# A change to a kernel

A Trainium2 kernel in Tile. Each change is traced through the code before it is run; then its result is given, and at the end why.

## The inputs

From the reference program:

~~~python
D_MODEL = 2048
BATCH = 1
SEQ = 512
DEPTH = 1
N_MIXERS = 2
GRID_W = 64
NA_HEADS = 16
NA_HEAD_DIM = D_MODEL // NA_HEADS
WIN_H = 8
WIN_W = 16
ML_PROJ_FACTOR = 2
ML_INNER = ML_PROJ_FACTOR * D_MODEL
ML_HEADS = 4
ML_HEAD_DIM = ML_INNER // ML_HEADS
ML_QKV_BLOCK = 4
ML_CONV_K = 4
ML_CHUNK = 64
MLP_HIDDEN = 4 * D_MODEL
RMS_EPS = 1e-6
LN_EPS = 1e-5
kernel_name = 'hybrid_natten_mlstm_encoder'
_drawn_inputs = setup_inputs
def setup_inputs(seed: int = 0) -> dict:
    key = jax.random.key(seed)
    ks = iter(jax.random.split(key, 32))
    nrm = lambda shape, s: jax.random.normal(next(ks), shape, jnp.float32) * s
    n_a = (DEPTH + N_MIXERS - 1) // N_MIXERS
    n_m = DEPTH // N_MIXERS
    D, I, NH = D_MODEL, ML_INNER, ML_HEADS
    f_bias = jnp.tile(jnp.linspace(3.0, 6.0, NH, dtype=jnp.float32), 2)
    return {
        'x': nrm((BATCH, SEQ, D), 1.0),
        'norm_mix': 1.0 + nrm((DEPTH, D), 0.02),
        'norm_mlp': 1.0 + nrm((DEPTH, D), 0.02),
        'na_w_qkv': nrm((n_a, D, 3 * D), D ** -0.5),
        'na_q_gain': 1.0 + nrm((n_a, NA_HEAD_DIM), 0.02),
        'na_k_gain': 1.0 + nrm((n_a, NA_HEAD_DIM), 0.02),
        'na_rel_bias': nrm((n_a, NA_HEADS, 2 * WIN_H - 1, 2 * WIN_W - 1), 0.1),
        'na_w_o': nrm((n_a, D, D), D ** -0.5),
        'ml_w_up': nrm((n_m, D, 2 * I), D ** -0.5),
        'ml_conv_w': nrm((n_m, ML_CONV_K, I), ML_CONV_K ** -0.5),
        'ml_conv_b': nrm((n_m, I), 0.02),
        'ml_w_q': nrm((n_m, I // ML_QKV_BLOCK, ML_QKV_BLOCK, ML_QKV_BLOCK), ML_QKV_BLOCK ** -0.5),
        'ml_w_k': nrm((n_m, I // ML_QKV_BLOCK, ML_QKV_BLOCK, ML_QKV_BLOCK), ML_QKV_BLOCK ** -0.5),
        'ml_w_v': nrm((n_m, I // ML_QKV_BLOCK, ML_QKV_BLOCK, ML_QKV_BLOCK), ML_QKV_BLOCK ** -0.5),
        'ml_w_ig': nrm((n_m, 3 * I, 2 * NH), (3 * I) ** -0.5),
        'ml_b_ig': nrm((n_m, 2 * NH), 0.1),
        'ml_w_fg': nrm((n_m, 3 * I, 2 * NH), (3 * I) ** -0.5),
        'ml_b_fg': f_bias[None, :] + nrm((n_m, 2 * NH), 0.1),
        'ml_out_norm': 1.0 + nrm((n_m, I), 0.02),
        'ml_skip': 1.0 + nrm((n_m, I), 0.02),
        'ml_w_down': nrm((n_m, I, D), I ** -0.5),
        'mlp_w1': nrm((DEPTH, D, MLP_HIDDEN), D ** -0.5),
        'mlp_w2': nrm((DEPTH, MLP_HIDDEN, D), MLP_HIDDEN ** -0.5),
    }
def setup_inputs(seed=0):
    import zlib
    import numpy as np
    out = dict(_drawn_inputs(seed))
    spreads = {}
    factors = {'norm_mix': 8.0,
     'norm_mlp': 8.889,
     'na_q_gain': 8.0,
     'na_k_gain': 8.0,
     'na_rel_bias': 3.809}
    for name, (base, spread) in spreads.items():
        noise = np.random.default_rng([zlib.crc32(name.encode()), seed]).standard_normal(out[name].shape)
        drawn = base * np.exp(spread * noise) if base else spread * noise
        out[name] = __import__('jax').numpy.asarray(drawn.astype(out[name].dtype))
    for name, factor in factors.items():
        out[name] = (out[name] * factor).astype(out[name].dtype)
    return out
~~~

## The kernel

This version passes the check below.

~~~python
from contextlib import ExitStack
import numpy as np
import concourse.bass as bass
import concourse.tile as tile
from concourse import mybir
from concourse.masks import make_identity
from concourse._compat import with_exitstack
F32 = mybir.dt.float32
F32R = mybir.dt.float32r
AF = mybir.ActivationFunctionType
ALU = mybir.AluOpType
AX = mybir.AxisListType
P = 128
T = 512
D = 2048
KT = D // P
ROWS, COLS = 8, 64
HEADS = 16
WIN_W = 16
HID = 8192
NCH = HID // D
QB = 4
NG = D // T
EPS = 1e-6
SCALE = float(P) ** -0.5
NEG = -3.0e38
KEYS = ((0, 3), (0, 1), (1, 2), (2, 3))
REACH = ((0, 1), (1, 2), (2, 3), (3, 0))
SPAN = ((0, 192, 64), (64, 320, 0), (192, 448, 0), (320, 512, 0))
class Unit:
    def __init__(self, name, src, act, done, kind):
        self.name, self.src, self.act, self.done, self.kind = name, src, act, done, kind
        self.n = KT // 4 if kind == "narrow" else KT
        self.raw, self.parts, self.ps = {}, {}, None
        self.load, self.before, self.after, self.lag = None, None, None, 0
@with_exitstack
def natten_mlp_kernel(ctx, tc, x_t, gains, w_qkv, bias, w_o, w1, w2, out_t):
    nc = tc.nc
    const = ctx.enter_context(tc.tile_pool(name="const", bufs=1))
    act = ctx.enter_context(tc.tile_pool(name="act", bufs=KT))
    res = ctx.enter_context(tc.tile_pool(name="res", bufs=KT))
    work = ctx.enter_context(tc.tile_pool(name="work", bufs=32))
    raw = ctx.enter_context(tc.tile_pool(name="raw", bufs=5))
    hl = ctx.enter_context(tc.tile_pool(name="hl", bufs=4))
    small = ctx.enter_context(tc.tile_pool(name="small", bufs=8))
    psum = ctx.enter_context(tc.tile_pool(name="psum", bufs=8, space=bass.MemoryType.PSUM))
    def wtile(name, dt=F32):
        return work.tile([P, T], dt, tag="w", name=name)
    def bank(name):
        return psum.tile([P, T], F32, tag="b", name=name)
    def ttile(name):
        return small.tile([P, T], F32, tag="t", name=name, bufs=2)
    def pair(in_act, name):
        if in_act:
            return (act.tile([P, T], F32R, tag="h", name=f"{name}h"), act.tile([P, T], F32R, tag="l", name=f"{name}l"))
        return wtile(f"{name}h", F32R), wtile(f"{name}l", F32R)
    def split(src, name, in_act=False, gain=None):
        h, l = pair(in_act, name)
        if gain is None:
            nc.scalar.activation(h, src, AF.Copy)
            nc.vector.tensor_tensor(out=l, in0=src, in1=h.bitcast(F32), op=ALU.subtract)
        else:
            nc.scalar.activation(h, src, AF.Copy, scale=gain)
            nc.vector.scalar_tensor_tensor(out=l, in0=src, scalar=gain, in1=h.bitcast(F32),
                                           op0=ALU.mult, op1=ALU.subtract)
        return h, l
    gain = const.tile([P, 2 * KT + 2], F32, name="gain")
    nc.scalar.dma_start(out=gain, in_=gains)
    g_mix, g_mlp = gain[:, :KT], gain[:, KT:2 * KT]
    g_q, g_k = gain[:, 2 * KT:2 * KT + 1], gain[:, 2 * KT + 1:]
    nc.scalar.preload_act_table_set("natural_log_exp_and_others")
    ident = const.tile([P, P], F32, name="ident")
    make_identity(nc, ident)
    ones_r = {}
    for n in (P, D):
        tmp = ttile(f"ones_{n}")
        nc.vector.memset(tmp[:, :P], 1.0 / n)
        ones_r[n] = const.tile([P, P], F32R, name=f"ones_r_{n}")
        nc.vector.tensor_copy(out=ones_r[n], in_=tmp[:, :P])
    eps = const.tile([P, 1], F32, name="eps")
    nc.vector.memset(eps, EPS)
    side = []
    pos = [0]
    def later(lag, fn):
        side.append((pos[0] + lag, fn))
    def run_side(until):
        while True:
            due = sorted((s for s in side if s[0] <= until), key=lambda s: s[0])
            if not due:
                return
            for s in due:
                side.remove(s)
                s[1]()
    def load_raw(u, i):
        if i % 2:
            return
        t = raw.tile([P, 2, T], F32, tag="raw", name=f"w_{u.name}_{i}")
        if u.load is not None and i == 0:
            for m in range(2):
                u.load(m)
                nc.sync.dma_start(out=t[:, m], in_=u.src[m * P:(m + 1) * P])
        elif u.kind != "narrow":
            nc.sync.dma_start(out=t, in_=u.src[i * P:(i + 2) * P].rearrange("(k p) n -> p k n", p=P))
        else:
            nc.sync.dma_start(out=t.rearrange("p a (k n) -> p (a k) n", n=P),
                              in_=u.src[i * T:(i + 2) * T].rearrange("(k p) n -> p k n", p=P))
        if u.load is not None and i:
            u.load(i)
            u.load(i + 1)
        u.raw[i], u.raw[i + 1] = t[:, 0], t[:, 1]
    def split_raw(u, i):
        h = hl.tile([P, T], F32R, tag="wh", name=f"wh_{u.name}_{i}")
        l = hl.tile([P, T], F32R, tag="wl", name=f"wl_{u.name}_{i}")
        s = u.raw.pop(i)
        nc.scalar.activation(h, s, AF.Copy)
        nc.vector.tensor_tensor(out=l, in0=s, in1=h.bitcast(F32), op=ALU.subtract)
        u.parts[i] = (h, l)
    def multiply(u, i):
        if u.ps is None:
            u.ps = [bank(f"mm_{u.name}_{j}") for j in range(1 if u.kind == "narrow" else 4)]
        wh, wl = u.parts.pop(i)
        for n in range(4):
            c = slice(n * P, (n + 1) * P)
            k, ps = (4 * i + n, u.ps[0]) if u.kind == "narrow" else (i, u.ps[n])
            ah, al = u.act[k]
            if u.kind == "tokens":
                ops = ((ah[:, c], wh), (ah[:, c], wl), (al[:, c], wh))
            else:
                ops = ((wh[:, c], ah), (wh[:, c], al), (wl[:, c], ah))
            for m, (a, b) in enumerate(ops):
                nc.tensor.matmul(out=ps, lhsT=a, rhs=b, start=(k == 0 and m == 0), stop=(k == KT - 1 and m == 2))
    def run(chunks):
        AHEAD, LOAD = 3, 9
        loaded = prepared = 0
        for n, (u, i) in enumerate(chunks):
            while loaded < min(n + LOAD + 1, len(chunks)):
                load_raw(*chunks[loaded])
                loaded += 1
            if u.before is not None:
                u.before(i)
            while prepared < min(n + AHEAD + 1, len(chunks)):
                split_raw(*chunks[prepared])
                prepared += 1
            multiply(u, i)
            pos[0] += 1
            if u.after is not None:
                u.after(i)
            if i == u.n - 1 and u.lag:
                later(u.lag, lambda u=u: u.done(u.ps))
            elif i == u.n - 1:
                u.done(u.ps)
            run_side(pos[0])
    rstd = const.tile([P, T], F32, name="rstd")
    def inverse_rms(sq, n, name, then, lag=2, in_act=False):
        sh, sl = split(sq, f"{name}s", in_act)
        def finish():
            ms = bank(f"ms_{name}")
            nc.tensor.matmul(out=ms, lhsT=ones_r[n], rhs=sh, start=True, stop=False)
            nc.tensor.matmul(out=ms, lhsT=ones_r[n], rhs=sl, start=False, stop=True)
            if in_act:
                y, r = (act.tile([P, T], F32, tag=t, name=f"{name}{t}") for t in "hl")
            else:
                y, r = wtile(f"{name}y"), wtile(f"{name}n")
            nc.scalar.activation(y, ms, AF.Ln, bias=eps)
            nc.scalar.activation(y, y, AF.Exp, scale=-0.5)
            nc.vector.scalar_tensor_tensor(out=r, in0=y, scalar=-0.5, in1=y, op0=ALU.mult, op1=ALU.mult)
            nc.vector.scalar_tensor_tensor(out=r, in0=ms, scalar=eps, in1=r, op0=ALU.add, op1=ALU.mult)
            nc.vector.scalar_tensor_tensor(out=r, in0=r, scalar=1.5, in1=y, op0=ALU.add, op1=ALU.mult)
            then(y, r)
        later(lag, finish)
    xa, xt = [], {}
    sq_sum = const.tile([P, T], F32, name="sq_sum")
    r_mix = const.tile([P, QB], F32, name="r_mix")
    def load_x(k):
        xt[k] = wtile(f"x_{k}")
        nc.sync.dma_start(out=xt[k], in_=x_t[k * P:(k + 1) * P])
    def enter_x(k):
        xa.append(split(xt[k], f"x{k}", in_act=True, gain=g_mix[:, k:k + 1]))
    def add_square(k, total, src, sq):
        nc.scalar.activation(sq if k else total, src, AF.Square)
        if k:
            nc.gpsimd.tensor_tensor(out=total, in0=total, in1=sq, op=ALU.add)
    def keep_rstd(y, r):
        nc.scalar.activation(rstd, r, AF.Copy)
        ps = bank("r_mix")
        for j in range(QB):
            nc.tensor.transpose(out=ps[:, j * P:(j + 1) * P], in_=r[:, j * P:(j + 1) * P], identity=ident)
        nc.vector.tensor_copy(out=r_mix, in_=ps[:, ::P])
    oa = [None] * HEADS
    heads_out = []
    vs = {}
    bts = {}
    def enter_heads(h0, h1):
        for h in range(h0, h1):
            oa[h] = split(heads_out[h], f"oa_{h}", in_act=True)
    def load_bias(h):
        if h < HEADS:
            bts[h] = wtile(f"bt_{h}")
            nc.sync.dma_start(out=bts[h], in_=bias[h])
    def v_done(g):
        def done(ps):
            vs[g] = [split(ps[j], f"v{g}_{j}", gain=r_mix[:, j:j + 1]) for j in range(QB)]
        return done
    class Head:
        def __init__(self, h):
            self.h = h
            self.p = {}
        def normed(self, which, gain, then=None):
            def done(ps):
                name = f"{which}{self.h}"
                q = wtile(f"{name}r")
                nc.vector.tensor_tensor(out=q, in0=ps[0], in1=rstd, op=ALU.mult)
                sq = wtile(f"{name}s")
                nc.scalar.activation(sq, q, AF.Square)
                def norm(y, r):
                    cut = 64 if which == "q" else 0
                    for dst, src in ((slice(cut, T), slice(0, T - cut)), (slice(0, cut), slice(T - cut, T))):
                        if src.start < T:
                            nc.vector.scalar_tensor_tensor(out=y[:, dst], in0=q[:, src], scalar=gain, in1=r[:, src],
                                                           op0=ALU.mult, op1=ALU.mult)
                    setattr(self, which, split(y, name))
                inverse_rms(sq, P, name, norm)
                if then is not None:
                    then()
            return done
        def attend(self):
            load_bias(self.h + 1)
            later(3, lambda: self.scores(0))
            later(4, lambda: self.scores(1))
            later(6, self.transposed)
            later(8, self.mix)
        def scores(self, n):
            h = self.h
            s = bank(f"s_{h}_{n}")
            for i in range(2):
                b = 2 * n + i
                q = [z[:, b * P:(b + 1) * P] for z in self.q]
                if b == 0:
                    k = [z.rearrange("p (n m) -> p n m", m=P)[:, 0::3, :] for z in self.k]
                else:
                    k = [z[:, (b - 1) * P:(b + 1) * P] for z in self.k]
                o = s[:, i * 256:(i + 1) * 256]
                nc.tensor.matmul(out=o, lhsT=q[0], rhs=k[0], start=True, stop=False)
                nc.tensor.matmul(out=o, lhsT=q[0], rhs=k[1], start=False, stop=False)
                nc.tensor.matmul(out=o, lhsT=q[1], rhs=k[0], start=False, stop=True)
            t = wtile(f"t_{h}_{n}")
            halves = [t[:, i * 256:(i + 1) * 256] for i in range(2)]
            if n == 0:
                nc.vector.scalar_tensor_tensor(out=t, in0=s, scalar=SCALE, in1=bts[h], op0=ALU.mult, op1=ALU.add)
            else:
                bt = bts.pop(h)
                for i in range(2):
                    nc.vector.scalar_tensor_tensor(out=halves[i], in0=s[:, i * 256:(i + 1) * 256], scalar=SCALE,
                                                   in1=bt[:, 256:], op0=ALU.mult, op1=ALU.add)
            st = small.tile([P, 6], F32, tag="st", name=f"st_{h}_{n}")
            nc.vector.tensor_reduce(out=st[:, 0:2], in_=t.rearrange("p (b k) -> p b k", b=2), axis=AX.X, op=ALU.max,
                                    negate=True)
            for i in range(2):
                nc.scalar.activation(halves[i], halves[i], AF.Exp, bias=st[:, i:i + 1], accum_out=st[:, 2 + i:3 + i])
            nc.vector.reciprocal(out=st[:, 4:6], in_=st[:, 2:4])
            for i in range(2):
                nc.vector.tensor_scalar(out=halves[i], in0=halves[i], scalar1=st[:, 4 + i:5 + i], scalar2=None,
                                        op0=ALU.mult)
                self.p[2 * n + i] = halves[i]
        def transposed(self):
            h, p = self.h, self.p
            self.pt = []
            for n in range(2):
                ps = bank(f"pt_{h}_{n}")
                for i in range(2):
                    tile_ = 2 * n + i
                    for m, b in enumerate(REACH[tile_]):
                        key = KEYS[b].index(tile_) * P
                        nc.tensor.transpose(out=ps[:, (2 * i + m) * P:(2 * i + m + 1) * P], in_=p[b][:, key:key + P],
                                            identity=ident)
                ph, pl = split(ps, f"p{h}_{n}")
                self.pt += [(ph[:, :256], pl[:, :256]), (ph[:, 256:], pl[:, 256:])]
        def mix(self):
            h = self.h
            o = bank(f"o_{h}")
            c = slice((h % 4) * P, (h % 4 + 1) * P)
            for n, (ph, pl) in enumerate(self.pt):
                vh, vl = (z[:, c] for z in vs[h // 4][n])
                q0, q1, off = SPAN[n]
                ph, pl, dst = ph[:, off:off + q1 - q0], pl[:, off:off + q1 - q0], o[:, q0:q1]
                for m, (a, b) in enumerate(((vh, ph), (vh, pl), (vl, ph))):
                    nc.tensor.matmul(out=dst, lhsT=a, rhs=b, start=(n + m == 0), stop=(n == 3 and m == 2),
                                     skip_group_check=True)
            r = res.tile([P, T], F32, tag="r", name=f"at_{h}")
            nc.scalar.activation(r, o, AF.Copy)
            heads_out.append(r)
            if h == HEADS - 1:
                enter_heads(h, HEADS)
    units = []
    for g in range(NG):
        u = Unit(f"v{g}", w_qkv[:, 2 * D + g * T:2 * D + (g + 1) * T], xa, v_done(g), "tokens")
        units.append(u)
        for h in range(4 * g, 4 * g + 4):
            hd = Head(h)
            units.append(Unit(f"q{h}", w_qkv[:, h * P:(h + 1) * P], xa, hd.normed("q", g_q), "narrow"))
            units.append(Unit(f"k{h}", w_qkv[:, D + h * P:D + (h + 1) * P], xa, hd.normed("k", g_k, hd.attend), "narrow"))
    def enter_ahead(i):
        for k in ((0, 1) if i == 0 else (i + 1,) if i + 1 < KT else ()):
            enter_x(k)
        if i == KT // 2:
            load_bias(0)
    def squares(i):
        add_square(i, sq_sum, xt[i], xt[i])
        if i == KT - 1:
            inverse_rms(sq_sum, D, "x", keep_rstd, lag=1)
    units[0].after = squares
    units[0].load, units[0].lag = load_x, 2
    units[0].before = enter_ahead
    units[-1].after = lambda i: later(1, lambda: enter_heads(4 * i, min(4 * i + 4, HEADS - 1)))
    acc, xb = [], []
    def load_residual(g):
        def before(i):
            if i == 0:
                for f in range(4 * g, 4 * g + 4):
                    acc.append(res.tile([P, T], F32, tag="r", name=f"acc_{f}"))
                    nc.sync.dma_start(out=acc[f], in_=x_t[f * P:(f + 1) * P])
        return before
    def o_done(g):
        def done(ps):
            for f in range(4 * g, 4 * g + 4):
                nc.vector.tensor_tensor(out=acc[f], in0=ps[f % 4], in1=acc[f], op=ALU.add)
                xb.append(split(acc[f], f"a{f}", gain=g_mlp[:, f:f + 1]))
                add_square(f, sq_sum, acc[f], ttile(f"asq_{f}") if f else None)
            if g == NG - 1:
                inverse_rms(sq_sum, D, "a", keep_rstd2, lag=3, in_act=True)
        return done
    def keep_rstd2(y, r):
        nc.scalar.activation(rstd, r, AF.Copy)
    for g in range(NG):
        u = Unit(f"o{g}", w_o[:, g * T:(g + 1) * T], oa, o_done(g), "wide")
        u.before = load_residual(g)
        units.append(u)
    ha = {}
    def h_done(c):
        def done(ps):
            for s in ps:
                z = ttile(f"z_{c}_{len(ha[c])}")
                nc.vector.scalar_tensor_tensor(out=z, in0=s, scalar=0.0, in1=rstd, op0=ALU.max, op1=ALU.mult)
                nc.scalar.activation(z, z, AF.Square)
                ha[c].append(split(z, f"ha_{c}_{len(ha[c])}", in_act=True))
        return done
    def y_done(c, f0):
        def done(ps):
            for f, s in enumerate(ps, f0):
                nc.vector.tensor_tensor(out=acc[f], in0=acc[f], in1=s, op=ALU.add)
                if c == NCH - 1:
                    nc.sync.dma_start(out=out_t[f * P:(f + 1) * P], in_=acc[f])
        return done
    for c in range(NCH):
        ha[c] = []
        for g in range(NG):
            col = c * D + g * T
            units.append(Unit(f"h{c}_{g}", w1[:, col:col + T], xb, h_done(c), "wide"))
        rows = slice(c * D, (c + 1) * D)
        for g in range(NG):
            if c == NCH - 1 and g == NG - 1:
                for f in range(4 * g, 4 * g + 4):
                    units.append(Unit(f"y{c}_{g}_{f}", w2[rows, f * P:(f + 1) * P], ha[c], y_done(c, f), "narrow"))
            else:
                units.append(Unit(f"y{c}_{g}", w2[rows, g * T:(g + 1) * T], ha[c], y_done(c, 4 * g), "wide"))
    run([(u, i) for u in units for i in range(u.n)])
    run_side(1 << 30)
def kernel(**inputs):
    import concourse.bacc as bacc
    from concourse.bass_utils import run_bass_kernel_spmd
    a = {k: np.asarray(v) for k, v in inputs.items()}
    rb = a["na_rel_bias"][0]
    bias = np.full((HEADS, P, 2 * 2 * P), NEG, np.float32)
    r = np.arange(ROWS)[:, None, None]
    i = np.arange(ROWS)[None, None, :]
    u = np.arange(WIN_W)[None, :, None]
    for cl in range(WIN_W):
        rows = slice(cl * ROWS, (cl + 1) * ROWS)
        first, off = (u - cl + 7, P) if cl < 8 else (u - (cl - 8) + 15, 0)
        bias[:, rows, off:off + P] = rb[:, i - r + 7 + 0 * u, first + 0 * (i + r)].reshape(HEADS, ROWS, P)
        off = 2 * P + cl * ROWS
        bias[:, rows, off:off + P] = rb[:, i - r + 7 + 0 * u, u + 7 + 0 * (i + r)].reshape(HEADS, ROWS, P)
    ins = {
        "x_t": a["x"].reshape(ROWS, COLS, D).transpose(2, 1, 0).reshape(D, T),
        "gains": np.concatenate([a["norm_mix"].reshape(KT, P), a["norm_mlp"].reshape(KT, P),
                                 a["na_q_gain"].reshape(1, P), a["na_k_gain"].reshape(1, P)]).T,
        "w_qkv": a["na_w_qkv"][0],
        "bias": bias,
        "w_o": a["na_w_o"][0],
        "w1": a["mlp_w1"][0],
        "w2": a["mlp_w2"][0],
    }
    nc = bacc.Bacc("TRN2", target_bir_lowering=False, num_devices=1)
    arrays, args = {}, []
    for name, v in ins.items():
        v = np.ascontiguousarray(v)
        arrays[f"in_{name}"] = v
        args.append(nc.dram_tensor(f"in_{name}", v.shape, mybir.dt.from_np(v.dtype), kind="ExternalInput").ap())
    out = nc.dram_tensor("out_0", (D, T), F32, kind="ExternalOutput").ap()
    with tile.TileContext(nc) as tc:
        natten_mlp_kernel(tc, *args, out)
    res = run_bass_kernel_spmd(nc, [arrays], core_ids=[0])
    y = res.results[0]["out_0"].reshape(D, COLS, ROWS).transpose(2, 1, 0)
    return np.ascontiguousarray(y).reshape(a["x"].shape)
~~~

## The check

Each version is built for the chip and then run in the instruction-level simulator with its race detector on. The run must end, and the outputs must be finite and agree with the reference within bounds. A version can fail by a data race, a semaphore race, a deadlock, NaN or inf, wrong values, a read of memory that it has not written, or a refusal by the build. The simulator fills memory that was never written with NaN and refuses most reads of bytes that still belong to an earlier tile. Tile gives a tile its slot at its first write; tiles of one tag take their slots in the order in which the code first writes them, while other ready work may be reordered; a deadlock over slots is found when the kernel is built.

## Change 1, to the kernel above

~~~diff
--- before.py
+++ after.py
@@ -7,6 +7,7 @@
 from concourse._compat import with_exitstack
 F32 = mybir.dt.float32
 F32R = mybir.dt.float32r
+BF16 = mybir.dt.bfloat16
 AF = mybir.ActivationFunctionType
 ALU = mybir.AluOpType
 AX = mybir.AxisListType
@@ -25,6 +26,8 @@
 SCALE = float(P) ** -0.5
 NEG = -3.0e38
 KEYS = ((0, 3), (0, 1), (1, 2), (2, 3))
+WARM = 10
+STEP, WAIT, PAIR = 1, 5, 3
 REACH = ((0, 1), (1, 2), (2, 3), (3, 0))
 SPAN = ((0, 192, 64), (64, 320, 0), (192, 448, 0), (320, 512, 0))
 class Unit:
@@ -54,16 +57,30 @@
         if in_act:
             return (act.tile([P, T], F32R, tag="h", name=f"{name}h"), act.tile([P, T], F32R, tag="l", name=f"{name}l"))
         return wtile(f"{name}h", F32R), wtile(f"{name}l", F32R)
-    def split(src, name, in_act=False, gain=None):
+    def split(*args, **kwargs):
+        steps = split_steps(*args, **kwargs)
+        while True:
+            try:
+                next(steps)
+            except StopIteration as end:
+                return end.value
+    def split_steps(src, name, in_act=False, gain=None):
         h, l = pair(in_act, name)
         if gain is None:
             nc.scalar.activation(h, src, AF.Copy)
+            yield STEP
             nc.vector.tensor_tensor(out=l, in0=src, in1=h.bitcast(F32), op=ALU.subtract)
         else:
             nc.scalar.activation(h, src, AF.Copy, scale=gain)
+            yield STEP
             nc.vector.scalar_tensor_tensor(out=l, in0=src, scalar=gain, in1=h.bitcast(F32),
                                            op0=ALU.mult, op1=ALU.subtract)
         return h, l
+    warm = const.tile([P, T], BF16, name="warm")
+    nc.vector.memset(warm, 1.0)
+    ps = bank("warm")
+    for _ in range(WARM):
+        nc.tensor.matmul(out=ps, lhsT=warm[:, :P], rhs=warm, start=True, stop=True)
     gain = const.tile([P, 2 * KT + 2], F32, name="gain")
     nc.scalar.dma_start(out=gain, in_=gains)
     g_mix, g_mlp = gain[:, :KT], gain[:, KT:2 * KT]
@@ -83,6 +100,10 @@
     pos = [0]
     def later(lag, fn):
         side.append((pos[0] + lag, fn))
+    def start(steps):
+        wait = next(steps, None)
+        if wait is not None:
+            later(wait, lambda: start(steps))
     def run_side(until):
         while True:
             due = sorted((s for s in side if s[0] <= until), key=lambda s: s[0])
@@ -97,8 +118,8 @@
         t = raw.tile([P, 2, T], F32, tag="raw", name=f"w_{u.name}_{i}")
         if u.load is not None and i == 0:
             for m in range(2):
+                nc.sync.dma_start(out=t[:, m], in_=u.src[m * P:(m + 1) * P])
                 u.load(m)
-                nc.sync.dma_start(out=t[:, m], in_=u.src[m * P:(m + 1) * P])
         elif u.kind != "narrow":
             nc.sync.dma_start(out=t, in_=u.src[i * P:(i + 2) * P].rearrange("(k p) n -> p k n", p=P))
         else:
@@ -108,27 +129,39 @@
             u.load(i)
             u.load(i + 1)
         u.raw[i], u.raw[i + 1] = t[:, 0], t[:, 1]
-    def split_raw(u, i):
+    def split_raw(u, i, gap):
         h = hl.tile([P, T], F32R, tag="wh", name=f"wh_{u.name}_{i}")
         l = hl.tile([P, T], F32R, tag="wl", name=f"wl_{u.name}_{i}")
         s = u.raw.pop(i)
-        nc.scalar.activation(h, s, AF.Copy)
+        u.parts[i] = (h, l)
+        if gap:
+            nc.scalar.activation(h, s, AF.Copy)
+            yield gap
+        else:
+            nc.vector.tensor_copy(out=h, in_=s)
         nc.vector.tensor_tensor(out=l, in0=s, in1=h.bitcast(F32), op=ALU.subtract)
-        u.parts[i] = (h, l)
     def multiply(u, i):
         if u.ps is None:
             u.ps = [bank(f"mm_{u.name}_{j}") for j in range(1 if u.kind == "narrow" else 4)]
         wh, wl = u.parts.pop(i)
+        ops = []
         for n in range(4):
             c = slice(n * P, (n + 1) * P)
             k, ps = (4 * i + n, u.ps[0]) if u.kind == "narrow" else (i, u.ps[n])
             ah, al = u.act[k]
             if u.kind == "tokens":
-                ops = ((ah[:, c], wh), (ah[:, c], wl), (al[:, c], wh))
+                halves = ((ah[:, c], wh), (ah[:, c], wl), (al[:, c], wh))
             else:
-                ops = ((wh[:, c], ah), (wh[:, c], al), (wl[:, c], ah))
-            for m, (a, b) in enumerate(ops):
-                nc.tensor.matmul(out=ps, lhsT=a, rhs=b, start=(k == 0 and m == 0), stop=(k == KT - 1 and m == 2))
+                halves = ((wh[:, c], ah), (wh[:, c], al), (wl[:, c], ah))
+            ops += [(ps, k, m, a, b) for m, (a, b) in enumerate(halves)]
+        if pos[0] == 0:
+            ops.sort(key=lambda op: op[2])
+        for n, (ps, k, m, a, b) in enumerate(ops):
+            nc.tensor.matmul(out=ps, lhsT=a, rhs=b, start=(k == 0 and m == 0), stop=(k == KT - 1 and m == 2))
+            if n % 3 == 2:
+                pos[0] += 1
+                if n < 11:
+                    run_side(pos[0])
     def run(chunks):
         AHEAD, LOAD = 3, 9
         loaded = prepared = 0
@@ -136,13 +169,14 @@
             while loaded < min(n + LOAD + 1, len(chunks)):
                 load_raw(*chunks[loaded])
                 loaded += 1
-            if u.before is not None:
+            if u.before is not None and n:
                 u.before(i)
-            while prepared < min(n + AHEAD + 1, len(chunks)):
-                split_raw(*chunks[prepared])
+            while prepared < min(n + (AHEAD if n else 1) + 1, len(chunks)):
+                start(split_raw(*chunks[prepared], 0 if prepared == 0 else 2 * STEP))
                 prepared += 1
+            if n == 0:
+                u.before(i)
             multiply(u, i)
-            pos[0] += 1
             if u.after is not None:
                 u.after(i)
             if i == u.n - 1 and u.lag:
@@ -151,23 +185,33 @@
                 u.done(u.ps)
             run_side(pos[0])
     rstd = const.tile([P, T], F32, name="rstd")
-    def inverse_rms(sq, n, name, then, lag=2, in_act=False):
-        sh, sl = split(sq, f"{name}s", in_act)
-        def finish():
-            ms = bank(f"ms_{name}")
-            nc.tensor.matmul(out=ms, lhsT=ones_r[n], rhs=sh, start=True, stop=False)
-            nc.tensor.matmul(out=ms, lhsT=ones_r[n], rhs=sl, start=False, stop=True)
-            if in_act:
-                y, r = (act.tile([P, T], F32, tag=t, name=f"{name}{t}") for t in "hl")
-            else:
-                y, r = wtile(f"{name}y"), wtile(f"{name}n")
-            nc.scalar.activation(y, ms, AF.Ln, bias=eps)
-            nc.scalar.activation(y, y, AF.Exp, scale=-0.5)
-            nc.vector.scalar_tensor_tensor(out=r, in0=y, scalar=-0.5, in1=y, op0=ALU.mult, op1=ALU.mult)
-            nc.vector.scalar_tensor_tensor(out=r, in0=ms, scalar=eps, in1=r, op0=ALU.add, op1=ALU.mult)
-            nc.vector.scalar_tensor_tensor(out=r, in0=r, scalar=1.5, in1=y, op0=ALU.add, op1=ALU.mult)
-            then(y, r)
-        later(lag, finish)
+    def inverse_rms(sq, n, name, new):
+        half = P // 2
+        t = ttile(f"{name}t")
+        nc.scalar.activation(t[:half], sq[half:], AF.Copy)
+        yield STEP
+        nc.vector.tensor_tensor(out=t[:half], in0=t[:half], in1=sq[:half], op=ALU.add)
+        yield STEP
+        parts = new(f"{name}s", F32R)
+        nc.scalar.activation(parts[:half], t[:half], AF.Copy)
+        yield STEP
+        nc.vector.tensor_tensor(out=parts[half:], in0=t[:half], in1=parts[:half].bitcast(F32), op=ALU.subtract)
+        yield WAIT
+        ms = bank(f"ms_{name}")
+        nc.tensor.matmul(out=ms, lhsT=ones_r[n], rhs=parts, start=True, stop=True)
+        yield STEP
+        y, r = new(f"{name}y", F32), new(f"{name}n", F32)
+        nc.scalar.activation(y, ms, AF.Ln, bias=eps)
+        yield STEP
+        nc.scalar.activation(y, y, AF.Exp, scale=-0.5)
+        yield STEP
+        nc.scalar.activation(r, y, AF.Square, scale=0.5 ** 0.5)
+        yield STEP
+        nc.vector.scalar_tensor_tensor(out=r, in0=ms, scalar=eps, in1=r, op0=ALU.add, op1=ALU.mult)
+        yield STEP
+        nc.vector.scalar_tensor_tensor(out=r, in0=r, scalar=-1.5, in1=y, op0=ALU.add, op1=ALU.mult)
+        yield STEP
+        return r, y
     xa, xt = [], {}
     sq_sum = const.tile([P, T], F32, name="sq_sum")
     r_mix = const.tile([P, QB], F32, name="r_mix")
@@ -180,19 +224,19 @@
         nc.scalar.activation(sq if k else total, src, AF.Square)
         if k:
             nc.gpsimd.tensor_tensor(out=total, in0=total, in1=sq, op=ALU.add)
-    def keep_rstd(y, r):
-        nc.scalar.activation(rstd, r, AF.Copy)
+    def norm_x():
+        r, _ = yield from inverse_rms(sq_sum, D, "x", wtile)
+        nc.scalar.activation(rstd, r, AF.Copy, scale=-1.0)
         ps = bank("r_mix")
         for j in range(QB):
-            nc.tensor.transpose(out=ps[:, j * P:(j + 1) * P], in_=r[:, j * P:(j + 1) * P], identity=ident)
+            nc.tensor.transpose(out=ps[:, j * P:(j + 1) * P], in_=rstd[:, j * P:(j + 1) * P], identity=ident)
         nc.vector.tensor_copy(out=r_mix, in_=ps[:, ::P])
     oa = [None] * HEADS
     heads_out = []
     vs = {}
     bts = {}
-    def enter_heads(h0, h1):
-        for h in range(h0, h1):
-            oa[h] = split(heads_out[h], f"oa_{h}", in_act=True)
+    def enter_head(h):
+        oa[h] = split(heads_out[h], f"oa_{h}", in_act=True)
     def load_bias(h):
         if h < HEADS:
             bts[h] = wtile(f"bt_{h}")
@@ -205,30 +249,62 @@
         def __init__(self, h):
             self.h = h
             self.p = {}
-        def normed(self, which, gain, then=None):
-            def done(ps):
-                name = f"{which}{self.h}"
-                q = wtile(f"{name}r")
-                nc.vector.tensor_tensor(out=q, in0=ps[0], in1=rstd, op=ALU.mult)
-                sq = wtile(f"{name}s")
-                nc.scalar.activation(sq, q, AF.Square)
-                def norm(y, r):
-                    cut = 64 if which == "q" else 0
-                    for dst, src in ((slice(cut, T), slice(0, T - cut)), (slice(0, cut), slice(T - cut, T))):
-                        if src.start < T:
-                            nc.vector.scalar_tensor_tensor(out=y[:, dst], in0=q[:, src], scalar=gain, in1=r[:, src],
-                                                           op0=ALU.mult, op1=ALU.mult)
-                    setattr(self, which, split(y, name))
-                inverse_rms(sq, P, name, norm)
-                if then is not None:
-                    then()
-            return done
-        def attend(self):
-            load_bias(self.h + 1)
-            later(3, lambda: self.scores(0))
-            later(4, lambda: self.scores(1))
-            later(6, self.transposed)
-            later(8, self.mix)
+        def normed(self, which, gain, ps):
+            name = f"{which}{self.h}"
+            q = wtile(f"{name}r")
+            nc.vector.tensor_tensor(out=q, in0=ps[0], in1=rstd, op=ALU.mult)
+            yield STEP
+            sq = ttile(f"{name}q")
+            nc.scalar.activation(sq, q, AF.Square)
+            yield STEP
+            r, y = yield from inverse_rms(sq, P, name, wtile)
+            cut = 64 if which == "q" else 0
+            for dst, src in ((slice(cut, T), slice(0, T - cut)), (slice(0, cut), slice(T - cut, T))):
+                if src.start < T:
+                    nc.vector.scalar_tensor_tensor(out=y[:, dst], in0=q[:, src], scalar=gain, in1=r[:, src],
+                                                   op0=ALU.mult, op1=ALU.mult)
+            yield STEP
+            return (yield from split_steps(y, name))
+        def query(self, ps):
+            self.q = yield from self.normed("q", g_q, ps)
+        def attend(self, ps):
+            h = self.h
+            load_bias(h + 1)
+            self.k = yield from self.normed("k", g_k, ps)
+            yield WAIT
+            start(self.scores(0))
+            yield PAIR
+            yield from self.scores(1)
+            yield WAIT
+            pt = []
+            for n in range(2):
+                ps = bank(f"pt_{h}_{n}")
+                for i, tile_ in enumerate((2 * n, 2 * n + 1)):
+                    for m, b in enumerate(REACH[tile_]):
+                        key = KEYS[b].index(tile_) * P
+                        nc.tensor.transpose(out=ps[:, (2 * i + m) * P:(2 * i + m + 1) * P],
+                                            in_=self.p[b][:, key:key + P], identity=ident)
+                pt.append(ps)
+            yield STEP
+            for n in range(2):
+                ph, pl = yield from split_steps(pt[n], f"p{h}_{n}")
+                pt += [(ph[:, :256], pl[:, :256]), (ph[:, 256:], pl[:, 256:])]
+            yield WAIT
+            o = bank(f"o_{h}")
+            c = slice((h % 4) * P, (h % 4 + 1) * P)
+            for n, (ph, pl) in enumerate(pt[2:]):
+                vh, vl = (z[:, c] for z in vs[h // 4][n])
+                q0, q1, off = SPAN[n]
+                ph, pl, dst = ph[:, off:off + q1 - q0], pl[:, off:off + q1 - q0], o[:, q0:q1]
+                for m, (a, b) in enumerate(((vh, ph), (vh, pl), (vl, ph))):
+                    nc.tensor.matmul(out=dst, lhsT=a, rhs=b, start=(n + m == 0), stop=(n == 3 and m == 2),
+                                     skip_group_check=True)
+            yield STEP
+            r = res.tile([P, T], F32, tag="r", name=f"at_{h}")
+            nc.scalar.activation(r, o, AF.Copy)
+            heads_out.append(r)
+            if h == HEADS - 1:
+                enter_head(h)
         def scores(self, n):
             h = self.h
             s = bank(f"s_{h}_{n}")
@@ -243,6 +319,7 @@
                 nc.tensor.matmul(out=o, lhsT=q[0], rhs=k[0], start=True, stop=False)
                 nc.tensor.matmul(out=o, lhsT=q[0], rhs=k[1], start=False, stop=False)
                 nc.tensor.matmul(out=o, lhsT=q[1], rhs=k[0], start=False, stop=True)
+            yield STEP
             t = wtile(f"t_{h}_{n}")
             halves = [t[:, i * 256:(i + 1) * 256] for i in range(2)]
             if n == 0:
@@ -252,53 +329,29 @@
                 for i in range(2):
                     nc.vector.scalar_tensor_tensor(out=halves[i], in0=s[:, i * 256:(i + 1) * 256], scalar=SCALE,
                                                    in1=bt[:, 256:], op0=ALU.mult, op1=ALU.add)
+            yield STEP
             st = small.tile([P, 6], F32, tag="st", name=f"st_{h}_{n}")
             nc.vector.tensor_reduce(out=st[:, 0:2], in_=t.rearrange("p (b k) -> p b k", b=2), axis=AX.X, op=ALU.max,
                                     negate=True)
+            yield STEP
             for i in range(2):
                 nc.scalar.activation(halves[i], halves[i], AF.Exp, bias=st[:, i:i + 1], accum_out=st[:, 2 + i:3 + i])
+            yield STEP
             nc.vector.reciprocal(out=st[:, 4:6], in_=st[:, 2:4])
             for i in range(2):
                 nc.vector.tensor_scalar(out=halves[i], in0=halves[i], scalar1=st[:, 4 + i:5 + i], scalar2=None,
                                         op0=ALU.mult)
                 self.p[2 * n + i] = halves[i]
-        def transposed(self):
-            h, p = self.h, self.p
-            self.pt = []
-            for n in range(2):
-                ps = bank(f"pt_{h}_{n}")
-                for i in range(2):
-                    tile_ = 2 * n + i
-                    for m, b in enumerate(REACH[tile_]):
-                        key = KEYS[b].index(tile_) * P
-                        nc.tensor.transpose(out=ps[:, (2 * i + m) * P:(2 * i + m + 1) * P], in_=p[b][:, key:key + P],
-                                            identity=ident)
-                ph, pl = split(ps, f"p{h}_{n}")
-                self.pt += [(ph[:, :256], pl[:, :256]), (ph[:, 256:], pl[:, 256:])]
-        def mix(self):
-            h = self.h
-            o = bank(f"o_{h}")
-            c = slice((h % 4) * P, (h % 4 + 1) * P)
-            for n, (ph, pl) in enumerate(self.pt):
-                vh, vl = (z[:, c] for z in vs[h // 4][n])
-                q0, q1, off = SPAN[n]
-                ph, pl, dst = ph[:, off:off + q1 - q0], pl[:, off:off + q1 - q0], o[:, q0:q1]
-                for m, (a, b) in enumerate(((vh, ph), (vh, pl), (vl, ph))):
-                    nc.tensor.matmul(out=dst, lhsT=a, rhs=b, start=(n + m == 0), stop=(n == 3 and m == 2),
-                                     skip_group_check=True)
-            r = res.tile([P, T], F32, tag="r", name=f"at_{h}")
-            nc.scalar.activation(r, o, AF.Copy)
-            heads_out.append(r)
-            if h == HEADS - 1:
-                enter_heads(h, HEADS)
+    def run_on(steps):
+        return lambda ps: start(steps(ps))
     units = []
     for g in range(NG):
         u = Unit(f"v{g}", w_qkv[:, 2 * D + g * T:2 * D + (g + 1) * T], xa, v_done(g), "tokens")
         units.append(u)
         for h in range(4 * g, 4 * g + 4):
             hd = Head(h)
-            units.append(Unit(f"q{h}", w_qkv[:, h * P:(h + 1) * P], xa, hd.normed("q", g_q), "narrow"))
-            units.append(Unit(f"k{h}", w_qkv[:, D + h * P:D + (h + 1) * P], xa, hd.normed("k", g_k, hd.attend), "narrow"))
+            units.append(Unit(f"q{h}", w_qkv[:, h * P:(h + 1) * P], xa, run_on(hd.query), "narrow"))
+            units.append(Unit(f"k{h}", w_qkv[:, D + h * P:D + (h + 1) * P], xa, run_on(hd.attend), "narrow"))
     def enter_ahead(i):
         for k in ((0, 1) if i == 0 else (i + 1,) if i + 1 < KT else ()):
             enter_x(k)
@@ -307,14 +360,16 @@
     def squares(i):
         add_square(i, sq_sum, xt[i], xt[i])
         if i == KT - 1:
-            inverse_rms(sq_sum, D, "x", keep_rstd, lag=1)
+            start(norm_x())
     units[0].after = squares
-    units[0].load, units[0].lag = load_x, 2
+    units[0].load, units[0].lag = load_x, 12 * STEP + WAIT + 2
     units[0].before = enter_ahead
-    units[-1].after = lambda i: later(1, lambda: enter_heads(4 * i, min(4 * i + 4, HEADS - 1)))
+    units[-1].after = lambda i: later(2, lambda: enter_head(i))
     acc, xb = [], []
     def load_residual(g):
         def before(i):
+            if g == 0 and i + 4 < HEADS - 1:
+                enter_head(i + 4)
             if i == 0:
                 for f in range(4 * g, 4 * g + 4):
                     acc.append(res.tile([P, T], F32, tag="r", name=f"acc_{f}"))
@@ -327,10 +382,12 @@
                 xb.append(split(acc[f], f"a{f}", gain=g_mlp[:, f:f + 1]))
                 add_square(f, sq_sum, acc[f], ttile(f"asq_{f}") if f else None)
             if g == NG - 1:
-                inverse_rms(sq_sum, D, "a", keep_rstd2, lag=3, in_act=True)
+                start(norm_a())
         return done
-    def keep_rstd2(y, r):
-        nc.scalar.activation(rstd, r, AF.Copy)
+    def norm_a():
+        yield 8
+        r, _ = yield from inverse_rms(sq_sum, D, "a", lambda name, dt: act.tile([P, T], dt, tag="h", name=name))
+        nc.scalar.activation(rstd, r, AF.Copy, scale=-1.0)
     for g in range(NG):
         u = Unit(f"o{g}", w_o[:, g * T:(g + 1) * T], oa, o_done(g), "wide")
         u.before = load_residual(g)
@@ -350,6 +407,14 @@
                 nc.vector.tensor_tensor(out=acc[f], in0=acc[f], in1=s, op=ALU.add)
                 if c == NCH - 1:
                     nc.sync.dma_start(out=out_t[f * P:(f + 1) * P], in_=acc[f])
+        def last(ps):
+            f = KT - 1
+            for i, queue in enumerate((nc.sync, nc.scalar)):
+                half = slice(i * 256, (i + 1) * 256)
+                nc.vector.tensor_tensor(out=acc[f][:, half], in0=acc[f][:, half], in1=ps[0][:, half], op=ALU.add)
+                queue.dma_start(out=out_t[f * P:(f + 1) * P, half], in_=acc[f][:, half])
+        if c == NCH - 1 and f0 == KT - 1:
+            return last
         return done
     for c in range(NCH):
         ha[c] = []
~~~

### Trace

1. The diff in order.
 - Constants: `BF16`, `WARM`, `STEP, WAIT, PAIR = 1, 5, 3`.
 - `split` becomes a driver over generator `split_steps`.
 - `warm`: a const tile [128,512] bf16, one PSUM bank, ten matmuls.
 - `start` re-queues a generator through `later`.
 - `load_raw`: weight DMA before `u.load`.
 - `split_raw`: generator, `wl` delayed by `gap`.
 - `multiply`: op list, sorted for the first chunk, `pos` advances four per chunk, side work between matmuls.
 - `run`: first chunk prepares two splits, then `before`.
 - `inverse_rms`: folds 128 partitions to 64, one matmul, negative result; tags `t`, `w` or act `h`.
 - `norm_x`, `Head`, `norm_a`: generators.
 - `enter_head` singly, tags `h`, `l`, `r`; lag 19 for v0.
 - `last`: two half stores on two queues.

2. Space. Bytes per partition: work 32×2048 = 65536; act 2×16×2048 = 65536; res 32768; raw 5×4096 = 20480; hl 8×2048 = 16384; tag `t` 4096; `st` 8×32 = 256. Const: gain 160, ident 512, ones 1024, eps 32, rstd 2048, sq_sum 2048, r_mix 32 = 5856. Sum 210912; `warm` adds 1024, giving 211936. The Trainium skill's SBUF page gives about 208 KiB usable, 212992. About 1 KiB remains.

3. Warm-up. `nc.vector.memset(warm, 1.0)` covers the tile before the matmuls read it. Each has `start=True` into one bank, 512 fp32. Nobody reads the bank, and its last access comes before any other PSUM use, so the slot is free again.

4. First chunk. `prepared < min(0+1+1, …)` starts chunks 0 and 1. Chunk 0 has gap 0: `tensor_copy` then subtract, no yield. Chunk 1 writes `wh`, and its `wl` comes at pos 2, inside `multiply(0)`. Is `xa[0]` there? `u.before(i)` at n = 0 enters x 0 and 1 before `multiply`. The sort on `op[2]` puts m = 0 of four distinct banks first, so each `start` still precedes its bank's additions.

5. hl and raw slots. At n = 1 chunks 2, 3, 4 start: with chunk 1 that is four `wh`, chunk 0 having been consumed. In the steady state chunk n+3 writes `wl` at pos+2, within `multiply(n)`, and reads come three chunks later. Raw: at n = 1 pair 5 takes pair 0's slot; chunk 1's delayed read was emitted in `multiply(0)`. At odd n from 3 on pair (n+9)/2 takes the slot of chunks n-1 and n, whose `wl` was emitted by `multiply(n-2)`. No cycle.

6. Arithmetic of `inverse_rms`. t = sq[64:] + sq[:64]; parts[:64] holds the rounded t, parts[64:] the remainder, so the ones matmul over 128 rows gives the mean. All 128 rows are written before it. The Copy reads partitions 64–127 and writes 0–63, and the subtract writes 64–127; both subtract inputs start at 0, so the two-quadrant hazard does not apply. Then `Square, scale=0.5 ** 0.5` gives y²/2, next (ms+eps)·y²/2, next (r−1.5)·y: the negated Newton value. Does the sign leak? `rstd` is copied with `scale=-1.0` in both norms, and `r_mix` transposes `rstd`. For heads both q and k are negated, so their product keeps its sign. The return `r, y` matches the unpacking; y is overwritten only after r is final.

7. When is `rstd` ready? v0 ends at pos P; `start(norm_x())` has nine STEPs and one WAIT, so 14: rstd and r_mix at P+14. q0 finishes at P+16 and reads rstd after that; v0's `done` runs at P+19 and reads r_mix. PSUM at P+16: four v0 banks, q0, ms_x, r_mix, k0 is eight at most. ms_q0 comes at P+24 or later, after v0's banks were read.

8. Tag `t`, two slots. For a norm done at d: sq at d+1, t at d+2, sq's last read d+3, t's last read d+5. The next norm begins at d+16. norm_x uses only one slot, at P to P+5. The `asq` tiles finish at o3's done; norm_a's t comes eight later, z tiles at +64. Never three alive.

9. A head's clock. k done at K: norm and split end K+18, scores(0) K+23, scores(1) K+26 ending K+30, transposes K+35, splits K+36 to K+38, mix K+43, copy K+44. `self.q` is set at K+2 (its done was K−16, plus 18), before K+23. scores(0) ends K+27, so all four `self.p` exist by K+35. The last head of a group needs `vs[g]` at K+43 and v(g+1) is done at K+64, so eight v tiles at once.

10. Work peak: at next k's norm, v 8, next q halves 2, norm tiles r, s, y, n plus new halves 6, bias 2, t 2, p halves 4: 24 of 32. At o0's done (K+64) all attention tiles are finished, and xb takes exactly 32 over the four `o_done`; norm_a draws from act instead. No work tile is first written after that.

11. Entering heads. k15's `after(i)` queues `enter_head(i)` at +2: oa[0..3], each after xa slots 0–3 and onward were consumed. o0's `before(i)` enters i+4 for i = 0..10; head 14's copy is at K+12 and it is entered at K+40. oa[15] is entered at K+44, inside o0's chunk 10 or 11; its read starts at K+60. oa[3] at K+2 is read in chunk 3. `ops` looks up `u.act[k]` at the start of each multiply, after the entries exist. Every index is set first.

12. Tag `r`: at K, at_0..13 are emitted, and acc_0..3 need 18 of 16. at_0 to at_2 had their readers emitted by K, and at_4's enters in the same `before`. at_14 and at_15 follow after more readers. Closed by order of code.

13. norm_a: three act `h` tiles take slots of oa whose last reader was in o3, already emitted. It ends at Q+22; h0_0 reads rstd at Q+64. ms_a is written while h0_0 holds four banks; o3's four were read in `o_done`.

14. PSUM groups split by side work: side functions write their own banks, and the Trainium skill's PSUM page limits a `first_mm` clear to the bank written, so the open group keeps its bits. Tail: `last` adds halves 0–255 and 256–511 of acc[15], stores each after its add, covering all columns.

15. Forecast: the riskiest new accesses are the shared two-slot tag `t` and the head-entry timing, closed by the pos counts in steps 8 and 11; the narrowest margin is the 1 KiB of SBUF in step 2. Nothing found fails, so a pass is expected.

Verdict before the run: it passes the check (chance of passing: 88 in 100).

### Result

The version passed the check.

## Why change 1 passed

A near version read memory that it had not written, or went out of bounds:

~~~text
RuntimeError: Attempt to read data for sbuf tensor wl_v0_0_140 (id: 36) accessed memory that's uninitialized
~~~

From that version to this one (the hunks that bear on the fault; 9 others are left out):

~~~diff
--- before.py
+++ after.py
@@ -123,11 +130,14 @@
             u.load(i + 1)
         u.raw[i], u.raw[i + 1] = t[:, 0], t[:, 1]
-    def split_raw(u, i):
+    def split_raw(u, i, gap):
         h = hl.tile([P, T], F32R, tag="wh", name=f"wh_{u.name}_{i}")
         l = hl.tile([P, T], F32R, tag="wl", name=f"wl_{u.name}_{i}")
         s = u.raw.pop(i)
         u.parts[i] = (h, l)
-        nc.scalar.activation(h, s, AF.Copy)
-        yield 2 * STEP
+        if gap:
+            nc.scalar.activation(h, s, AF.Copy)
+            yield gap
+        else:
+            nc.vector.tensor_copy(out=h, in_=s)
         nc.vector.tensor_tensor(out=l, in0=s, in1=h.bitcast(F32), op=ALU.subtract)
     def multiply(u, i):
@@ -140,12 +151,16 @@
             ah, al = u.act[k]
             if u.kind == "tokens":
-                ops = ((ah[:, c], wh), (ah[:, c], wl), (al[:, c], wh))
+                halves = ((ah[:, c], wh), (ah[:, c], wl), (al[:, c], wh))
             else:
-                ops = ((wh[:, c], ah), (wh[:, c], al), (wl[:, c], ah))
-            for m, (a, b) in enumerate(ops):
-                nc.tensor.matmul(out=ps, lhsT=a, rhs=b, start=(k == 0 and m == 0), stop=(k == KT - 1 and m == 2))
-            pos[0] += 1
-            if n < 3:
-                run_side(pos[0])
+                halves = ((wh[:, c], ah), (wh[:, c], al), (wl[:, c], ah))
+            ops += [(ps, k, m, a, b) for m, (a, b) in enumerate(halves)]
+        if pos[0] == 0:
+            ops.sort(key=lambda op: op[2])
+        for n, (ps, k, m, a, b) in enumerate(ops):
+            nc.tensor.matmul(out=ps, lhsT=a, rhs=b, start=(k == 0 and m == 0), stop=(k == KT - 1 and m == 2))
+            if n % 3 == 2:
+                pos[0] += 1
+                if n < 11:
+                    run_side(pos[0])
     def run(chunks):
         AHEAD, LOAD = 3, 9
@@ -155,9 +170,11 @@
                 load_raw(*chunks[loaded])
                 loaded += 1
-            if u.before is not None:
+            if u.before is not None and n:
                 u.before(i)
-            while prepared < min(n + AHEAD + 1, len(chunks)):
-                start(split_raw(*chunks[prepared]))
+            while prepared < min(n + (AHEAD if n else 1) + 1, len(chunks)):
+                start(split_raw(*chunks[prepared], 0 if prepared == 0 else 2 * STEP))
                 prepared += 1
+            if n == 0:
+                u.before(i)
             multiply(u, i)
             if u.after is not None:
~~~

Each weight tile was already split into `wh` and `wl`; the change separates the two writes for every chunk after the first. `wh` is written at once, but `wl` now comes after `yield gap`, and it is written only when `run_side` reaches a position two higher. That is safe for chunks started well ahead, because chunk n+3 gets its `wl` inside `multiply` of chunk n.

Chunk 0 has no such lead. It is started at position 0 and multiplied at position 0.

The near version shows this. Its `split_raw` always does `yield 2 * STEP`, so `wl_v0_0` is due at position 2. Its `multiply` issues all three matmuls for n = 0, `(ah[:, c], wl)` being the second, before the first `pos[0] += 1`. So `wl_v0_0` is read before its writer is emitted, and the message names `wl_v0_0` as uninitialized.

The line that keeps this version right is `start(split_raw(*chunks[prepared], 0 if prepared == 0 else 2 * STEP))`. Gap 0 takes the `else` branch, `nc.vector.tensor_copy(out=h, in_=s)`, and falls through to the subtract without yielding.

The sort alone would not have been enough. It places four `wh` products first, but the fifth matmul reads `wl` while `pos[0]` is 1. That variant was not run.

Chunk 1 still yields. Its `wl` is emitted at position 2 of `multiply` for chunk 0, before its own multiply.

The rule, that bytes must be written before they are read, comes from the stated check and the message.

The trace in hindsight. Step 4 decided it: "Chunk 0 has gap 0: `tensor_copy` then subtract, no yield", with chunk 1's `wl` "at pos 2, inside `multiply(0)`". Step 5 extends this to later chunks. Both conclusions stand on a recount.

Step 8 is false in one number: "norm_x uses only one slot, at P to P+5". With no square step in front, the copy is at P, the add at P+1, the rounding at P+2 and the last subtract at P+3. The two-slot conclusion stands.

The pass settles, for the build and simulator, the roughly 1 KiB SBUF margin of step 2 (211936 bytes of about 208 KiB) and the slot orders of steps 8 to 13. It settles nothing about a chip.

To carry over. When a producer is turned into a generator that yields between its writes, check the first trip separately: compare the position at which the delayed write is emitted with the position at which the first consumer is issued.
